# A change to a kernel

A Trainium2 kernel in Tile for eight cores. Each change is traced through the code before it is run; then its result is given, and at the end why.

## The inputs

From the reference program:

~~~python
D_MODEL = 1024
BATCH = 1
SEQ = 256
DEPTH = 2
GRID_W = 64
CTX_LEN = 256
N_HEADS = 8
N_KV_HEADS = 2
HEAD_DIM = 64
GROUP = N_HEADS // N_KV_HEADS
WINDOW = 128
BLOCK = 128
ROPE_BASE = 10000.0
ROPE_FREQS = HEAD_DIM // 4
CONF_W = 256
CONF_K = 31
SC_W = 256
SC_K = 3
FN_W = 256
FN_GROUPS = 4
FN_GROUP_W = FN_W // FN_GROUPS
N_BRANCH = 4
Q_W = N_HEADS * HEAD_DIM
KV_W = N_KV_HEADS * HEAD_DIM
IN_SIZES = (Q_W, KV_W, KV_W, 2 * CONF_W, SC_W, SC_W, SC_W, FN_W, N_BRANCH * D_MODEL)
IN_W = Q_W + 2 * KV_W + 2 * CONF_W + 3 * SC_W + FN_W + N_BRANCH * D_MODEL
D_FF = 2816
FFN_K = 3
EPS = 1e-6
NEG_INF = -1e30
kernel_name = "hybrid_parallel_mixer_dit_block"
_drawn_inputs = setup_float32
def setup_float32(seed: int = 0) -> dict:
    key = jax.random.key(0)
    ks = jax.random.split(key, 25)
    D = D_MODEL
    def nrm(k, shape, s):
        return jax.random.normal(k, shape, jnp.float32) * s
    return {
        "x": nrm(ks[0], (BATCH, SEQ, D), 1.0),
        "c": nrm(ks[1], (BATCH, D), 1.0),
        "ctx": nrm(ks[2], (BATCH, CTX_LEN, D), 1.0),
        "c_ctx": nrm(ks[3], (D,), 1.0),
        "w_ada": nrm(ks[4], (DEPTH, D, 6 * D), 0.5 * D ** -0.5),
        "b_ada": nrm(ks[5], (DEPTH, 6 * D), 0.02),
        "g_mix": 1.0 + nrm(ks[6], (DEPTH, D), 0.02),
        "w_in": nrm(ks[7], (DEPTH, D, IN_W), D ** -0.5),
        "attn_sink": nrm(ks[8], (DEPTH, N_HEADS), 1.0),
        "conf_dw_w": nrm(ks[9], (DEPTH, CONF_K, CONF_W), CONF_K ** -0.5),
        "conf_dw_b": nrm(ks[10], (DEPTH, CONF_W), 0.02),
        "conf_ln_g": 1.0 + nrm(ks[11], (DEPTH, CONF_W), 0.02),
        "conf_ln_b": nrm(ks[12], (DEPTH, CONF_W), 0.02),
        "sc_w": nrm(ks[13], (DEPTH, SC_K, SC_W), SC_K ** -0.5),
        "w_br_attn": nrm(ks[14], (DEPTH, Q_W, D), Q_W ** -0.5),
        "w_br_conf": nrm(ks[15], (DEPTH, CONF_W, D), CONF_W ** -0.5),
        "w_br_sconv": nrm(ks[16], (DEPTH, SC_W, D), SC_W ** -0.5),
        "w_br_fourier": nrm(ks[17], (DEPTH, FN_W, D), FN_W ** -0.5),
        "w_out": nrm(ks[18], (DEPTH, D, D), D ** -0.5),
        "g_ffn": 1.0 + nrm(ks[19], (DEPTH, D), 0.02),
        "w_up": nrm(ks[20], (DEPTH, D, 2 * D_FF), D ** -0.5),
        "ffn_dw_w": nrm(ks[21], (DEPTH, FFN_K, D_FF), FFN_K ** -0.5),
        "ffn_dw_b": nrm(ks[22], (DEPTH, D_FF), 0.02),
        "w_down": nrm(ks[23], (DEPTH, D_FF, D), D_FF ** -0.5),
        "g_final": 1.0 + nrm(ks[24], (D,), 0.02),
    }
def setup_float32(seed=0):
    import zlib
    import numpy as np
    out = dict(_drawn_inputs(seed))
    spreads = {}
    factors = {'ctx': 3.307,
     'g_mix': 4.827,
     'attn_sink': 8.0,
     'conf_dw_b': 64.0,
     'conf_ln_g': 200.0,
     'conf_ln_b': 200.0,
     'g_ffn': 20.199,
     'ffn_dw_b': 29.533,
     'g_final': 23.077}
    for name, (base, spread) in spreads.items():
        noise = np.random.default_rng([zlib.crc32(name.encode()), seed]).standard_normal(out[name].shape)
        drawn = base * np.exp(spread * noise) if base else spread * noise
        out[name] = __import__('jax').numpy.asarray(drawn.astype(out[name].dtype))
    for name, factor in factors.items():
        out[name] = (out[name] * factor).astype(out[name].dtype)
    return out
def setup_inputs():
    return {k: jnp.asarray(v).astype(jnp.bfloat16) for k, v in setup_float32(0).items()}
~~~

## The kernel

This version passes the check below. Parts that the changes do not touch are left out, as marked.

~~~python
import numpy as np
import ml_dtypes
from concourse import mybir
import concourse.bass as bass
bf = mybir.dt.bfloat16
f32 = mybir.dt.float32
i32 = mybir.dt.int32
AF = mybir.ActivationFunctionType
ALU = mybir.AluOpType
AX = mybir.AxisListType
E8 = ("core_a", "core_b", "hbm")
G = [list(range(8))]
EPS = 1e-6
C, X = 0, 1
def input_shard_spec():
    return {
        "c": (None, E8),
        "c_ctx": (E8,),
        "w_ada": (None, E8, None),
        "conf_dw_w": (None, None, E8),
        "conf_dw_b": (None, E8),
        "sc_w": (None, None, E8),
# ... lines 23 to 26 left out
        "w_br_conf": (None, None, E8),
        "w_br_sconv": (None, None, E8),
        "w_br_fourier": (None, None, E8),
        "w_out": (None, None, E8),
        "w_down": (None, E8, None),
    }
def const_tables():
    p = np.arange(128)
    ident = np.eye(128)
    perm = np.zeros((128, 128))
    for m in range(128):
        if m % 32 < 16:
            perm[m + 16, m] = -1.0
        else:
            perm[m - 16, m] = 1.0
    q, k = p[:, None], p[None, :]
    mask0 = np.where(k <= q, 0.0, -1e30)
    mask1 = np.where(k >= q, 0.0, -1e30)
    rep = (p[:, None] % 32 == np.arange(32)[None, :]).astype(float)
    t = np.arange(256)
    inv = 10000.0 ** (-np.arange(16) / 16.0)
    d = p % 64
    pos = np.where((d // 32 == 0)[:, None], (t // 64)[None, :], (t % 64)[None, :])
    ang = pos * inv[d % 16][:, None]
    s = np.arange(256)
    tok = 2 * np.pi * ((s[:, None] * s[None, :]) % 256) / 256.0
    ct = (np.cos(tok) / 16.0).reshape(2, 128, 256).transpose(1, 0, 2).reshape(128, 512)
    st = (np.sin(tok) / 16.0).reshape(2, 128, 256).transpose(1, 0, 2).reshape(128, 512)
    shared = np.concatenate(
        [ident, perm, mask0, mask1, rep, np.cos(ang), np.sin(ang), ct, st], axis=1
    )
    c = np.arange(64)
    per = np.zeros((8, 128, 72))
    for r in range(8):
        per[r, :, r] = 1.0
        a = 2 * np.pi * ((c[:, None] * (32 * (r % 2) + np.arange(32))[None, :]) % 64) / 64.0
        per[r, 0:64, 8:40] = np.cos(a) / 8.0
        per[r, 0:64, 40:72] = -np.sin(a) / 8.0
    return shared.astype(ml_dtypes.bfloat16), per.astype(ml_dtypes.bfloat16)
def kernel(tc, ins, outs):
    nc = tc.nc
    V, S, PE, GP, SP = nc.vector, nc.scalar, nc.tensor, nc.gpsimd, nc.sync
    sh_np, per_np = const_tables()
    sh_dram = nc.inline_tensor(sh_np, name="shared_consts")
    per_dram = nc.inline_tensor(per_np.reshape(8 * 128, 72), name="per_core_consts")
    pid = SP.partition_id()
    from contextlib import ExitStack
    with ExitStack() as es:
        W = es.enter_context(tc.sbuf_pool(name="weights", bufs=1))
        A = es.enter_context(tc.sbuf_pool(name="acts", bufs=1))
        T2 = es.enter_context(tc.sbuf_pool(name="temps", bufs=2))
        PS = es.enter_context(tc.psum_pool(name="psmm", bufs=4))
        PQ = es.enter_context(tc.psum_pool(name="pssm", bufs=4))
        uid = [0]
        def nm(base):
            uid[0] += 1
            return f"{base}{uid[0]}"
        def wt(shape, dt=bf, base="w", tag=None):
            n = nm(base)
            return W.tile(shape, dt, name=n, tag=tag if tag is not None else n)
        BUFS = {"h": 4, "yrc": 2, "yrs": 2, "yrf": 2, "yra": 2, "gate": 4, "ex8": 5, "pd": 1,
                "sr": 3, "us": 2, "ysc": 2, "yfn": 2, "ya": 2, "vt": 3, "qT": 2, "kT": 3, "m": 2, "gd": 2,
                "xsnd": 2, "msnd": 2, "ssnd": 2, "yconf": 2, "rb": 2, "s2": 2, "rs": 3}
        def at(shape, dt=bf, base="a"):
            n = nm(base)
            if base in BUFS:
                return A.tile(shape, dt, name=n, tag=base, bufs=BUFS[base])
            return A.tile(shape, dt, name=n, tag=n)
        ONE = ("mg1", "mg2", "mg12", "cxc", "csq", "dg", "gl", "xsq")
        def tt_(shape, dt, tag):
            return T2.tile(shape, dt, name=nm(tag), tag=tag, bufs=1 if tag in ONE else 2)
        def psum():
            return PS.tile([128, 512], f32, name=nm("ps"), tag="mm")
        def psq():
            return PQ.tile([128, 512], f32, name=nm("pq"), tag="sm")
        hist = []
        flow = {"depth": 0, "after": None}
        def load(out, in_):
            d = SP.dma_start(out=out, in_=in_)
            dep = mybir.DependencyInfo(mybir.DependencyClass.Sync, mybir.DependencyReason.DATA)
            if flow["depth"] and len(hist) >= flow["depth"]:
                tc.add_manual_dep(d.ins, hist[-flow["depth"]].ins.name, dep, reason="load window")
            if flow["after"] is not None:
                tc.add_manual_dep(d.ins, flow["after"].ins.name, dep, reason="load start")
                flow["after"] = None
            hist.append(d)
            return d
        def loada(out, in_):
            return S.dma_start(out=out, in_=in_)
        ccol = wt([128, 2])
        load(ccol[:, 0:1], ins["c"].rearrange("o p -> p o"))
        loada(ccol[:, 1:2], ins["c_ctx"].rearrange("(p o) -> p o", o=1))
        xt = [at([128, 2, 1024], bf, "h") for _ in range(2)]
        xo = [at([128, 2, 128], bf, "xo") for _ in range(2)]
        src = [ins["ctx"][0], ins["x"][0]]
        cst = wt([128, 2080])
        ident = cst[:, 0:128]
        ada0 = wt([128, 2048], tag="big2")
        loada(ada0[:], ins["w_ada"][0][:, 0:2048])
        load(cst[:, 0:128], sh_dram[:, 0:128])
        loada(xt[X][:], src[X].rearrange("(t p) d -> p t d", p=128))
        loada(xt[C][:], src[C].rearrange("(t p) d -> p t d", p=128))
        perm = cst[:, 128:256]
        masks = [cst[:, 256:384], cst[:, 384:512]]
        rep = cst[:, 512:544]
        cosr = cst[:, 544:800]
        sinr = cst[:, 800:1056]
        ct = cst[:, 1056:1568].rearrange("p (k t) -> p k t", k=2)
        st = cst[:, 1568:2080].rearrange("p (k t) -> p k t", k=2)
        rows_b = wt([96, 128])
        load(rows_b[:], ins["b_ada"].rearrange("l (i p) -> (l i) p", p=128))
        rows_g = wt([16, 128])
        rows_a = wt([24, 128])
        load(rows_g[:], ins["g_mix"].rearrange("l (k p) -> (l k) p", p=128))
        Win, Wgt, Wbr, Wo, Wup, Wdn = ([None, None] for _ in range(6))
        def load_in(l):
            w = ins["w_in"][l].rearrange("(k p) c -> p k c", p=128)
            Win[l] = wt([128, 8, 416], tag="Win")
            r32, r64 = pid * 32, pid * 64
            for o, n, off in (
                (0, 32, r32 + 1024), (32, 32, r32 + 768),
                (224, 64, r64), (288, 64, (pid // 4) * 64 + 512), (352, 64, (pid // 4) * 64 + 640),
                (96, 32, r32 + 1536), (64, 32, r32 + 1280),
                (192, 32, r32 + 1792), (128, 64, (pid // 2) * 64 + 2048),
            ):
                load(Win[l][:, :, o : o + n], w[:, :, bass.ds(off, n)])
                if l == 0 and o == 352:
                    load_small()
        def load_gt(l):
            w = ins["w_in"][l].rearrange("(k p) c -> p k c", p=128)
            Wgt[l] = wt([128, 8, 4, 128], tag="big0" if l else None)
            for i in (2, 3, 0, 1):
                for k in (0, 4):
                    load(Wgt[l][:, k : k + 4, i, :], w[:, k : k + 4, bass.ds(pid * 128 + 2304 + 1024 * i, 128)])
        rows_c = wt([16, 4, 32])
        rows_d = wt([8, 32])
        lnc = wt([128, 2, 2, 2])
        sinkb = wt([128, 2])
        per = wt([128, 72])
        rows_e = wt([8, 352])
        def load_small():
            for l in range(2):
                cw = ins["conf_dw_w"][l]
                load(rows_c[8 * l : 8 * l + 8, 0:3, :], cw[0:24].rearrange("(j i) c -> i j c", i=8))
                load(rows_c[8 * l : 8 * l + 7, 3, :], cw[24:31])
            load(rows_d[0:2, :], ins["conf_dw_b"][:, :])
            load(rows_d[2:8, :], ins["sc_w"].rearrange("l k c -> (l k) c"))
            load(sinkb[:], ins["attn_sink"].rearrange("l o -> (l o)").partition_broadcast(128))
            load(cst[:, 128:], sh_dram[:, 128:])
            load(per[:], per_dram[bass.ds(pid * 128, 128), :])
        def load_br(l):
            Wbr[l] = wt([128, 10, 128])
            Wo[l] = wt([128, 8, 128])
            load(Wbr[l][:, 4:6, :], ins["w_br_conf"][l].rearrange("(q h) c -> q h c", h=2))
            load(Wbr[l][:, 6:8, :], ins["w_br_sconv"][l].rearrange("(q h) c -> q h c", h=2))
            load(Wbr[l][:, 8:10, :], ins["w_br_fourier"][l].rearrange("(q h) c -> q h c", h=2))
            load(Wbr[l][:, 0:4, :], ins["w_br_attn"][l].rearrange("(q h) c -> q h c", h=4))
            load(Wo[l][:], ins["w_out"][l].rearrange("(k p) c -> p k c", p=128))
        def load_ffn(l):
            Wup[l] = wt([128, 8, 2, 352], tag="big1" if l else None)
            Wdn[l] = wt([128, 3, 1024], tag="big2" if l else None)
            w = ins["w_up"][l].rearrange("(k p) c -> p k c", p=128)
            for k in range(0, 8, 2):
                for v in range(2):
                    load(Wup[l][:, k : k + 2, v, :], w[:, k : k + 2, bass.ds(pid * 352 + 2816 * v, 352)])
            for j in range(3):
                n = 128 if j < 2 else 96
                load(Wdn[l][0:n, j, :], ins["w_down"][l][128 * j : 128 * j + n, :])
        V.memset(rows_c[:], 0.0)
        adar = [wt([128, 4096], tag="big0"), wt([128, 6144], tag="big1")]
        load_in(0)
        for s in (C, X):
            load(xo[s][:], src[s].rearrange("(t p) d -> p t d", p=128)[:, :, bass.ds(pid * 128, 128)])
        flow["depth"] = 3
        load_gt(0)
        for i in range(4):
            load(adar[0][:, 1024 * i : 1024 * i + 1024], ins["w_ada"][0][:, 2048 + 1024 * i : 3072 + 1024 * i])
        load(rows_a[0:16, :], ins["g_ffn"].rearrange("l (k p) -> (l k) p", p=128))
        load(rows_a[16:24, :], ins["g_final"].rearrange("(k p) -> k p", p=128))
        for i, nme in enumerate(("conf_ln_g", "conf_ln_b")):
            load(lnc[:, i, :, :], ins[nme].rearrange("l (q h) -> q l h", h=2))
        load(rows_e[0:6, :], ins["ffn_dw_w"].rearrange("l k c -> (l k) c"))
        load(rows_e[6:8, :], ins["ffn_dw_b"][:, :])
        load_br(0)
        load_ffn(0)
        flow["depth"] = 2
        for i in range(6):
            load(adar[1][:, 1024 * i : 1024 * i + 1024], ins["w_ada"][1][:, 1024 * i : 1024 * i + 1024])
        glu = [at([128, 264], bf, "glu") for _ in range(2)]
        cxb = [at([32, 258], bf, "cxb") for _ in range(2)]
        abf = [at([128, 3, 2, 258], bf, "abf") for _ in range(2)]
        stdz = [at([128, 2, 2], bf, "stdz") for _ in range(2)]
        for s in (C, X):
            V.memset(glu[s][:], 0.0)
            V.memset(cxb[s][:], 0.0)
            V.memset(abf[s][:], 0.0)
            V.memset(stdz[s][:], 0.0)
        ones = wt([128, 128])
        V.memset(ones[:], 1.0)
        onesf = wt([128, 128], f32)
        V.memset(onesf[:], 1.0)
        ones256 = wt([128, 128])
        V.memset(ones256[:], 1.0 / 256)
        ones256 = ones256[:]
# ... lines 231 to 247 left out
        def bcast_diag(y):
            dg = tt_([128, 2, 128], f32, "dg")
            for t in range(2):
                V.tensor_scalar(dg[:, t, :], identf[:], y[:, t : t + 1], None, ALU.mult)
            return dg
        def bcast_mm(dg):
            pb = psq()
            PE.matmul(pb[:, 0:256], lhsT=onesf[:], rhs=dg[:].rearrange("p t q -> p (t q)"), start=True, stop=True)
            return pb[:, 0:256]
        def exchange(stream, sends):
            with tc.collective(
                replica_groups=G, shared_outs=[d for d, _, _ in sends], sems=len(sends), stream=stream
            ) as cc:
                incs = []
                for (d, sr, kw), sem in zip(sends, cc.sems):
                    incs.append(cc.remote_dma_broadcast_einops(d, sr, remote_sem=sem, **kw))
                for (d, sr, kw), sem, inc in zip(sends, cc.sems, incs):
                    cc.wait_inc(sem, inc, acquire=[d])
        AG = dict(repeat="R p f -> S p R f")
        def AGP(h):
            return dict(repeat="R (p h) f -> S (R p) h f", sizes={"h": h})
        ET = mybir.EngineType
        es.enter_context(tc.manual_schedule(engines={ET.PE, ET.DVE, ET.Activation, ET.Pool}))
        th = tt_([128, 2], f32, "sil")
        S.activation(th[:], ccol[:], AF.Tanh, scale=0.5)
        hc_ = tt_([128, 2], f32, "silh")
        V.tensor_scalar(hc_[:], ccol[:], 0.5, None, ALU.mult)
        silc = wt([128, 2])
        V.scalar_tensor_tensor(silc[:], th[:], 1.0, hc_[:], ALU.add, ALU.mult)
        m0 = psq()
        for j in range(16):
            PE.matmul(m0[:, 2 * j : 2 * j + 2], lhsT=ada0[:, 128 * j : 128 * j + 128], rhs=silc[:], start=True, stop=True)
        m0s = at([128, 32], f32)
        V.tensor_copy(m0s[:], m0[:, 0:32])
# ... lines 282 to 291 left out
        for s in (X, C):
            ssq = tt_([128, 2], f32, "ssq")
            j0 = at([128, 1024], bf, "ex8")
            S.activation(j0[:], xt[s][:, 0, :], AF.Square, accum_out=ssq[:, 0:1])
            j1 = at([128, 1024], bf, "ex8")
            if s == X:
                V.scalar_tensor_tensor(j1[:], xt[s][:, 1, :], 1.0, xt[s][:, 1, :], ALU.mult, ALU.mult, accum_out=ssq[:, 1:2])
            else:
                S.activation(j1[:], xt[s][:, 1, :], AF.Square, accum_out=ssq[:, 1:2])
            _, y_ = rsqrt_cols(ssq[:], 2, 1.0 / 1024)
            dg0 = tt_([128, 2, 128], bf, "dg0")
            for t in range(2):
                V.tensor_scalar(dg0[:, t, :], ident, y_[:, t : t + 1], None, ALU.mult)
            for k2 in range(4):
                p = psum() if s == X else psq()
                pts_[s].append(p)
                for kk in range(2):
                    for t in range(2):
                        PE.matmul(
                            p[:, 256 * kk + 128 * t : 256 * kk + 128 * t + 128],
                            lhsT=xt[s][:, t, 128 * (2 * k2 + kk) : 128 * (2 * k2 + kk) + 128],
                            rhs=dg0[:, t, :], start=True, stop=True,
                        )
            if s == X:
                PE.matmul(colp[:, 0:96], lhsT=rows_b[:, :], rhs=ident[0:96, 0:96], start=True, stop=True)
                V.tensor_copy(bada[:], colp[:, 0:96])
                PE.matmul(colp[:, 96:112], lhsT=rows_g[:], rhs=ident[0:16, 0:16], start=True, stop=True)
                V.tensor_copy(gmixc[:], colp[:, 96:112])
        gmix = lambda l: gmixc[:, 8 * l : 8 * l + 8]
        m0f = wt([128, 32], f32)
        V.tensor_reduce(m0f[:], m0r[:].rearrange("p r j -> p j r"), AX.X, ALU.add)
        m0v = m0f[:].rearrange("p (i s) -> p s i", s=2)
        Amix = [[None, None], [None, None]]
        Bmix = [[None, None], [None, None]]
        Affn = [[None, None], [None, None]]
        gt1 = [[None, None], [None, None]]
        gt2 = [[None, None], [None, None]]
        Bb_mix, Bb_ffn = [None, None], [None, None]
        for s in (X, C):
            si = 1 - s
            b_ = wt([128, 8], f32)
            V.tensor_tensor(b_[:], m0v[:, si, 0:8], bada[:, 0:8], ALU.add)
            a_ = wt([128, 8], f32)
            V.scalar_tensor_tensor(a_[:], m0v[:, si, 8:16], 1.0, bada[:, 8:16], ALU.add, ALU.add)
            V.tensor_tensor(a_[:], a_[:], gmix(0), ALU.mult)
            Amix[0][s], Bmix[0][s] = a_, b_
        for s in (X, C):
            for k in range(8):
                p = pts_[s][k // 2][:, 256 * (k % 2) : 256 * (k % 2) + 256]
                a_, b_ = Amix[0][s][:, k : k + 1], Bmix[0][s][:, k : k + 1]
                if k % 2 == 0:
                    V.tensor_scalar(hT[0][s][:, k, :], p, a_, b_, ALU.mult, ALU.add)
                else:
                    S.activation(hT[0][s][:, k, :], p, AF.Identity, scale=a_, bias=b_)
        def load_xm(s):
            p = psq()
            for t in range(2):
                PE.matmul(p[:, 128 * t : 128 * t + 128], lhsT=xo[s][:, t, :], rhs=ident, start=True, stop=True)
            S.copy(xm[s][:], p[:, 0:256])
        cvc = wt([128, 16], f32)
        cdg = [wt([128, 8, 32]) for _ in range(2)]
        cdc = wt([32, 8], f32)
        sdg = wt([32, 6, 32])
        sinkf = wt([128, 2], f32)
        nsink = wt([128, 2], f32)
        onehot = per[:, 0:8]
        w2 = per[0:64, 8:72]
        def mk_cdg(l):
            V.tensor_tensor(
                cdg[l][:], rep.unsqueeze(1).broadcast_to([128, 8, 32]),
                cvc[:, 8 * l : 8 * l + 8].unsqueeze(2).broadcast_to([128, 8, 32]), ALU.mult,
            )
        def conv_params():
            cvp = psq()
            PE.matmul(cvp[:, 0:16], lhsT=rows_c[:].rearrange("i j c -> i (j c)"), rhs=ident[0:16, 0:16], start=True, stop=True)
            V.tensor_scalar(cvc[:], cvp[:, 0:16], 0.5, None, ALU.mult)
            mk_cdg(0)
            cdp = psq()
            PE.matmul(cdp[0:32, 0:8], lhsT=rows_d[:], rhs=ident[0:8, 0:8], start=True, stop=True)
            V.tensor_copy(cdc[:], cdp[0:32, 0:8])
            V.tensor_tensor(
                sdg[:], ident[0:32, 0:32].unsqueeze(1).broadcast_to([32, 6, 32]),
                cdc[:, 2:8].unsqueeze(2).broadcast_to([32, 6, 32]), ALU.mult,
            )
            V.tensor_copy(sinkf[:], sinkb[:])
            V.tensor_scalar(nsink[:], sinkb[:], -1.0, None, ALU.mult)
        def more_params():
            V.tensor_scalar(lnh[:], lnc[:].rearrange("p i l h -> p (i l h)"), 0.5, None, ALU.mult)
            colf = psq()
            PE.matmul(colf[:, 0:24], lhsT=rows_a[:, :], rhs=ident[0:24, 0:24], start=True, stop=True)
            V.tensor_copy(gfc24[:], colf[:, 0:24])
            ffp = psq()
            for j in range(3):
                n = 128 if j < 2 else 96
                PE.matmul(ffp[0:n, 8 * j : 8 * j + 8], lhsT=rows_e[:, 128 * j : 128 * j + n], rhs=ident[0:8, 0:8], start=True, stop=True)
            for j in range(3):
                n = 128 if j < 2 else 96
                V.tensor_scalar(ffc[0:n, j, :], ffp[0:n, 8 * j : 8 * j + 8], 0.5, None, ALU.mult)
        lnh = wt([128, 8], f32)
        gfc24 = wt([128, 24], f32)
        gffn = lambda l: gfc24[:, 8 * l : 8 * l + 8]
        gfin = gfc24[:, 16:24]
        ffc = wt([128, 3, 8], f32)
        fdg = [wt([128, 3, 3, 128]) for _ in range(2)]
        def mk_fdg(l):
            for j in range(3):
                n = 128 if j < 2 else 96
                for k in range(3):
                    V.tensor_scalar(fdg[l][0:n, j, k, 0:n], ident[0:n, 0:n], ffc[0:n, j, 3 * l + k : 3 * l + k + 1], None, ALU.mult)
        fbias = lambda l, j, n: ffc[0:n, j, 6 + l : 7 + l]
        full = wt([128, 2, 96], f32)
        def rest_mods(l):
            n, o = (32, 16) if l == 0 else (48, 48)
            mr = psq()
            for j in range(n):
                PE.matmul(mr[:, 2 * j : 2 * j + 2], lhsT=adar[l][:, 128 * j : 128 * j + 128], rhs=silc[:], start=True, stop=True)
            ms = at([128, 96], f32, "msnd")
            V.tensor_copy(ms[:, 0 : 2 * n], mr[:, 0 : 2 * n])
            mrr = at([128, 8, 2 * n], f32, "ex8")
            exchange("m", [(mrr[:], ms[:, 0 : 2 * n], AG)])
            mf = tt_([128, 96], f32, "mf")
            V.tensor_reduce(mf[:, 0 : 2 * n], mrr[:].rearrange("p r j -> p j r"), AX.X, ALU.add)
            V.tensor_tensor(
                full[:, :, o : o + n], mf[:, 0 : 2 * n].rearrange("p (i s) -> p s i", s=2),
                bada[:, o : o + n].unsqueeze(1).broadcast_to([128, 2, n]), ALU.add,
            )
            for v, dst in ((0, Bb_mix), (3, Bb_ffn)):
                if l == 0 and v == 0:
                    continue
                bb = wt([128, 8, 2])
                q = 48 * l + 8 * v
                V.tensor_copy(bb[:], full[:, :, q : q + 8].rearrange("p s k -> p k s"))
                dst[l] = bb
            for s in (C, X):
                si = 1 - s
                f = lambda v: full[:, si, 48 * l + 8 * v : 48 * l + 8 * v + 8]
                if l == 1:
                    a_ = wt([128, 8], f32)
                    V.scalar_tensor_tensor(a_[:], f(1), 1.0, gmix(1), ALU.add, ALU.mult)
                    Amix[1][s] = a_
                    if s == C:
                        continue
                a_ = wt([128, 8], f32)
                V.scalar_tensor_tensor(a_[:], f(4), 1.0, gffn(l), ALU.add, ALU.mult)
                Affn[l][s] = a_
                for v, dst, sc in ((2, gt1, 0.5), (5, gt2, 1.0)):
                    j_ = wt([128, 8], f32)
                    g_ = wt([128, 1], f32)
                    V.scalar_tensor_tensor(j_[:], f(v), sc, onehot, ALU.mult, ALU.mult, accum_out=g_[:])
                    dst[l][s] = g_
        def shift_rows(groups, bb, n):
            t = wt([2, n])
            o = 0
            for fn, wd in groups:
                p = psq()
                for k in range(8):
                    PE.matmul(p[0:2, 0:wd], lhsT=bb[:, k, :], rhs=fn(k), start=(k == 0), stop=(k == 7))
                S.copy(t[:, o : o + wd], p[0:2, 0:wd])
                o += wd
            return t
        def shift_ffn(l):
            return shift_rows([(lambda k: Wup[l][:, k, 0, :], 352), (lambda k: Wup[l][:, k, 1, :], 352)], Bb_ffn[l], 704)
        def shift_in(l):
            return shift_rows(
                [(lambda k: Win[l][:, k, :], 416), (lambda k: Wgt[l][:, k, :, :].rearrange("p g c -> p (g c)"), 512)],
                Bb_mix[l], 928,
            )
        class Late:
            pass
        def arrive(s, sr, xr, A_):
            h = at([128, 8, 256], bf, "h")
            for k in range(8):
                if k in (2, 4, 7):
                    S.activation(h[:, k, :], xr[:, k, :], AF.Identity, scale=A_[:, k : k + 1])
                else:
                    V.tensor_scalar(h[:, k, :], xr[:, k, :], A_[:, k : k + 1], None, ALU.mult)
            lt = Late()
            ssum = tt_([128, 2], f32, "ssum")
            V.tensor_reduce(ssum[:], sr[:].rearrange("p r t -> p t r"), AX.X, ALU.add)
            v, y = rsqrt_cols(ssum[:], 2, 1.0 / 1024)
            lt.y = y
            lt.dg = bcast_diag(y)
            V.tensor_tensor(stdz[s][:, :, 1 - s], v[:], y[:], ALU.mult)
            return h, lt
        def scales(s, lt):
            pb = bcast_mm(lt.dg)
            pr = psq()
            for t in range(2):
                PE.matmul(pr[0:2, 128 * t : 128 * t + 128], lhsT=stdz[s][:, t, :], rhs=ident, start=True, stop=True)
            s2 = at([2, 256], bf, "s2")
            S.copy(s2[:], pr[0:2, 0:256])
            rb = at([128, 256], f32, "rb")
            V.tensor_copy(rb[:], pb)
            lt.rb = rb
            lt.s2 = s2
        def proj(p, lhs, h, lt=None, wb=None):
            for k in range(8):
                PE.matmul(p, lhsT=lhs(k), rhs=h[:, k, :], start=(k == 0), stop=(k == 7 and lt is None))
            if lt is not None and wb is not None:
                PE.matmul(p, lhsT=wb, rhs=lt.s2[:], start=False, stop=True)
        kc_store = [None, None]
        vc_store = [None, None]
        def values(l, p, h, lt, wb):
            for t in range(2):
                o = p[:, 64 * t : 64 * t + 64]
                for k in range(8):
                    PE.matmul(o, lhsT=h[:, k, 128 * t : 128 * t + 128], rhs=Win[l][:, k, 352:416], start=(k == 0), stop=(k == 7 and lt is None))
                if lt is not None:
                    PE.matmul(o, lhsT=lt.s2[:, 128 * t : 128 * t + 128], rhs=wb[:, 352:416], start=False, stop=True)
            vt = at([128, 2, 64], bf, "vt")
            if lt is None:
                S.copy(vt[:].rearrange("p t c -> p (t c)"), p[:, 0:128])
            else:
                for t in range(2):
                    S.activation(vt[:, t, :], p[:, 64 * t : 64 * t + 64], AF.Identity, scale=lt.y[:, t : t + 1])
            return vt
        def gates(l, h, lt, wb, out):
            for a, b in ((2, 3), (0, 1)):
                p = psum()
                for i, g in enumerate((a, b)):
                    proj(p[:, 256 * i : 256 * i + 256], lambda k: Wgt[l][:, k, g, :], h, lt, wb[:, 416 + 128 * g : 544 + 128 * g] if lt else None)
                    if i == 0:
                        yield
                gt_ = at([128, 512], bf, "gate")
                if lt is None:
                    S.activation(gt_[:], p[:], AF.Tanh, scale=0.5)
                else:
                    gl = tt_([128, 512], f32, "gl")
                    V.tensor_tensor(
                        gl[:].rearrange("p (a t) -> p a t", a=2), p[:].rearrange("p (a t) -> p a t", a=2),
                        lt.rb[:].unsqueeze(1).broadcast_to([128, 2, 256]), ALU.mult,
                    )
                    S.activation(gt_[:], gl[:], AF.Tanh, scale=0.5)
                out.append(gt_)
                yield
        def local(l, s, yr, h, lt=None, wb=None):
            def late(p, n):
                if lt is None:
                    return p
                t = tt_([128, 256], f32, "lt1")
                V.tensor_tensor(t[0:n], p, lt.rb[0:n], ALU.mult)
                return t[0:n]
            def pj(d_, o, n):
                proj(d_, lambda k: Win[l][:, k, o : o + n], h, lt)
            def fin(d_, o, n):
                if lt is not None:
                    PE.matmul(d_, lhsT=wb[:, o : o + n], rhs=lt.s2[:], start=False, stop=True)
# ... lines 539 to 579 left out
            if s == C:
                kc_store[l], vc_store[l] = kT, vt
            yield
            if s == X:
                pr = psq()
# ... lines 585 to 596 left out
            exchange(f"c{s}", [(yr["conf"][:], us[:], AGP(2))])
            yield
            ya = at([64, 256], bf, "ya")
            keys = [(kc_store[l], vc_store[l], 0), (kc_store[l], vc_store[l], 1)]
# ... lines 601 to 614 left out
            for qb in range(2):
# ... lines 616 to 627 left out
                esks.append(esk)
            yield
            pf = psq()
            for t in range(2):
# ... lines 632 to 646 left out
            V.tensor_tensor(ysc[:], pc2[0:32, 0:256], bs, ALU.mult)
            yield
            n_ = 0
            for half, tab in ((0, ct), (1, st)):
# ... lines 651 to 665 left out
            S.copy(yfn[:], pf[0:32, 256:512])
            yield
            py = psq()
            for qb in range(2):
# ... lines 670 to 679 left out
            )
            yield
        def conf_norm(l, u, out):
            pm = psq()
# ... lines 684 to 689 left out
            S.activation(sq[:].rearrange("p h f -> p (h f)"), xc[:].rearrange("p h f -> p (h f)"), AF.Square)
            yield
            pv = psq()
            for t in range(2):
# ... lines 694 to 696 left out
            dg = bcast_diag(y_)
            yield
            pb = bcast_mm(dg)
            yc = at([128, 2, 256], bf, "yconf")
# ... lines 701 to 710 left out
            out.append(yc)
            yield
        def send_x(s, po, g, xr, sr):
            snd = at([128, 256], bf, "xsnd")
# ... lines 715 to 717 left out
            V.scalar_tensor_tensor(xm[s][:], po, g[:], xm[s][:], ALU.mult, ALU.add)
            yield
            pq = psq()
            for t in range(2):
# ... lines 722 to 724 left out
            exchange(s, [(xr[:], snd[:], AG), (sr[:], ss[:], AG)])
            yield
        def merge(l, s, yr, gts, xr, sr):
            ycs = []
            cn = conf_norm(l, yr["conf"], ycs)
            next(cn)
            yield
            next(cn)
            yield
            next(cn)
            z1 = psum()
            for h in range(2):
                PE.matmul(z1[:, 0:256], lhsT=Wbr[l][:, 6 + h, :], rhs=yr["sc"][:, h, :], start=(h == 0), stop=(h == 1))
            for h in range(2):
                PE.matmul(z1[:, 256:512], lhsT=Wbr[l][:, 8 + h, :], rhs=yr["fn"][:, h, :], start=(h == 0), stop=(h == 1))
            t1 = tt_([128, 512], f32, "mg1")
            V.scalar_tensor_tensor(t1[:], gts[0][:], 1.0, z1[:], ALU.add, ALU.mult)
            t12 = tt_([128, 256], f32, "mg12")
            V.tensor_tensor(t12[:], t1[:, 0:256], t1[:, 256:512], ALU.add)
            yield
            yc = ycs[0]
            z2 = psum()
            for h in range(4):
                PE.matmul(z2[:, 0:256], lhsT=Wbr[l][:, h, :], rhs=yr["attn"][:, h, :], start=(h == 0), stop=(h == 3))
            for h in range(2):
                PE.matmul(z2[:, 256:512], lhsT=Wbr[l][:, 4 + h, :], rhs=yc[:, h, :], start=(h == 0), stop=(h == 1))
            t2 = tt_([128, 512], f32, "mg2")
            V.scalar_tensor_tensor(t2[:, 0:256], gts[1][:, 0:256], 1.0, z2[:, 0:256], ALU.add, ALU.mult)
            V.tensor_tensor(t12[:], t12[:], t2[:, 0:256], ALU.add)
            V.scalar_tensor_tensor(t2[:, 256:512], gts[1][:, 256:512], 1.0, z2[:, 256:512], ALU.add, ALU.mult)
            m_ = at([128, 256], bf, "m")
            V.tensor_tensor(m_[:], t12[:], t2[:, 256:512], ALU.add)
            mr = at([128, 8, 256], bf, "ex8")
            exchange(s, [(mr[:], m_[:], AG)])
            yield
            po = psum()
            for k in range(8):
                PE.matmul(po[:, 0:256], lhsT=Wo[l][:, k, :], rhs=mr[:, k, :], start=(k == 0), stop=(k == 7))
            yield from send_x(s, po[:, 0:256], gt1[l][s], xr, sr)
        def ffn(l, s, xr_in, sr_in, wb, xr_out, sr_out):
            h, lt = arrive(s, sr_in, xr_in, Affn[l][s])
            gd = at([128, 3, 256], bf, "gd")
            ps = []
            def wcols(j):
                return 128 if j < 2 else 96
            def up(j):
                n = wcols(j)
                pair = [psum(), psum()]
                for v in range(2):
                    proj(pair[v][0:n, 0:256], lambda k: Wup[l][:, k, v, 128 * j : 128 * j + n], h, lt)
                ps.append(pair)
            def fin(j):
                n = wcols(j)
                for v in range(2):
                    p = ps[j][v][0:n, 0:256]
                    PE.matmul(p, lhsT=wb[:, 352 * v + 128 * j : 352 * v + 128 * j + n], rhs=lt.s2[:], start=False, stop=True)
                for v in range(2):
                    V.tensor_tensor(abf[s][0:n, j, v, 1:257], ps[j][v][0:n, 0:256], lt.rb[0:n], ALU.mult)
            def conv(j):
                n = 128 if j < 2 else 96
                pc = psq()
                for k in range(3):
                    PE.matmul(pc[0:n, 0:256], lhsT=fdg[l][0:n, j, k, 0:n], rhs=abf[s][0:n, j, 0, k : k + 256], start=(k == 0), stop=(k == 2))
                th = tt_([128, 256], f32, "th32")
                S.activation(th[0:n], pc[0:n, 0:256], AF.Tanh, bias=fbias(l, j, n))
                u = tt_([128, 256], f32, "v32")
                V.scalar_tensor_tensor(u[0:n], pc[0:n, 0:256], fbias(l, j, n), abf[s][0:n, j, 1, 1:257], ALU.add, ALU.mult)
                V.scalar_tensor_tensor(gd[0:n, j, :], th[0:n], 1.0, u[0:n], ALU.add, ALU.mult)
            up(0)
            up(1)
            yield
            scales(s, lt)
            fin(0)
            fin(1)
            up(2)
            conv(0)
            yield
            fin(2)
            conv(1)
            yield
            conv(2)
            yield
            pd = at([128, 8, 256], bf, "pd")
            for s2 in range(4):
                p = psum()
                for ss in range(2):
                    for j in range(3):
                        n = 128 if j < 2 else 96
                        S_ = 2 * s2 + ss
                        PE.matmul(
                            p[:, 256 * ss : 256 * ss + 256], lhsT=Wdn[l][0:n, j, 128 * S_ : 128 * S_ + 128],
                            rhs=gd[0:n, j, :], start=(j == 0), stop=(j == 2),
                        )
                dst = pd[:, 2 * s2 : 2 * s2 + 2, :].rearrange("p a f -> p (a f)")
                if s2 % 2 == 0:
                    V.tensor_copy(dst, p[:])
                else:
                    S.copy(dst, p[:])
            rc = at([128, 8, 256], bf, "ex8")
            exchange(s, [(rc[:], pd[:], dict(rearrange="R p S f -> S p R f"))])
            yield
            po = psum()
            for k in range(8):
                PE.matmul(po[:, 0:256], lhsT=ident, rhs=rc[:, k, :], start=(k == 0), stop=(k == 7))
            yield from send_x(s, po[:, 0:256], gt2[l][s], xr_out, sr_out)
        def ctx_kv(r2c, wb):
            hC, ltC = arrive(C, r2c[1], r2c[0], Amix[1][C])
            p = psum()
            proj(p[0:64, 0:256], lambda k: Win[1][:, k, 288:352], hC, ltC)
            yield
            scales(C, ltC)
            PE.matmul(p[0:64, 0:256], lhsT=wb[:, 288:352], rhs=ltC.s2[:], start=False, stop=True)
            kc1 = at([64, 256], bf, "kT")
            V.tensor_tensor(kc1[:], p[0:64, 0:256], ltC.rb[0:64], ALU.mult)
            vc1 = values(1, psum(), hC, ltC, wb)
            kc_store[1], vc_store[1] = kc1, vc1
            yield
        def mk_yr():
            return {
                "conf": at([128, 2, 256], bf, "yrc"),
                "sc": at([128, 2, 256], bf, "yrs"),
                "fn": at([128, 2, 256], bf, "yrf"),
                "attn": at([128, 4, 256], bf, "yra"),
            }
        mx_ = lambda: (at([128, 8, 256], bf, "ex8"), at([128, 8, 2], f32, "sr"))
        def go(*gens):
            for g in gens:
                next(g, None)
        yrs = [mk_yr() for _ in range(2)]
        g0 = [[], []]
        lX = local(0, X, yrs[X], hT[0][X])
        lC = local(0, C, yrs[C], hT[0][C])
        gX = gates(0, hT[0][X], None, None, g0[X])
        gC = gates(0, hT[0][C], None, None, g0[C])
        go(lX)
        conv_params()
        go(lC, lX, lC, lX, gX, lC, lX, gX, lX, lC, lX, lC, gX, lC, gX)
        more_params()
        load_xm(X)
        load_xm(C)
        rX, rC = mx_(), mx_()
        mX = merge(0, X, yrs[X], g0[X], *rX)
        mC = merge(0, C, yrs[C], g0[C], *rC)
        go(mX, gC, mX, gC)
        mk_fdg(0)
        go(mX, gC, mX)
        rest_mods(0)
        go(gC, mC, mX, mC)
        load_in(1)
        load_gt(1)
        go(mX, mC)
        wbf0 = shift_ffn(0)
        go(mC)
        rest_mods(1)
        load_ffn(1)
        load_br(1)
        qX, qC = mx_(), mx_()
        fX = ffn(0, X, rX[0], rX[1], wbf0, *qX)
        go(mC, fX, mC, fX, fX, fX, fX)
        fC = ffn(0, C, rC[0], rC[1], wbf0, *qC)
        go(fC, fC, fX, fC, fX, fC)
        mk_fdg(1)
        mk_cdg(1)
        wbi1 = shift_in(1)
        go(fC)
        hX, ltX = arrive(X, qX[1], qX[0], Amix[1][X])
        yr1 = mk_yr()
        g1 = []
        lX = local(1, X, yr1, hX, ltX, wbi1)
        gX = gates(1, hX, ltX, wbi1, g1)
        go(lX, fC, lX, fC)
        wbf1 = shift_ffn(1)
        kv = ctx_kv(qC, wbi1)
        go(gX, kv, gX, kv, lX, gX, lX, gX, lX, lX)
        r3 = mx_()
        r4 = mx_()
        mX = merge(1, X, yr1, g1, *r3)
        go(mX, mX, mX, mX, mX, mX)
        fX = ffn(1, X, r3[0], r3[1], wbf1, *r4)
        go(fX, fX, fX, fX, fX)
        gfd = wt([128, 8, 128])
        for k in range(8):
            V.tensor_scalar(gfd[:, k, :], ident, gfin[:, k : k + 1], None, ALU.mult)
        go(fX, fX)
        ssum = tt_([128, 2], f32, "ssum")
        ot = at([128, 2, 1024], bf, "h")
        ps = []
        for t in range(2):
            for hf in range(2):
                p = psum()
                for kk in range(4):
                    k = 4 * hf + kk
                    PE.matmul(p[:, 128 * kk : 128 * kk + 128], lhsT=r4[0][:, k, 128 * t : 128 * t + 128], rhs=gfd[:, k, :], start=True, stop=True)
                ps.append(p)
        V.tensor_reduce(ssum[:], r4[1][:].rearrange("p r t -> p t r"), AX.X, ALU.add)
        _, y_ = rsqrt_cols(ssum[:], 2, 1.0 / 1024)
        for t in range(2):
            for hf in range(2):
                dst = ot[:, t, 512 * hf : 512 * hf + 512]
                if hf == 0:
                    V.tensor_scalar(dst, ps[2 * t + hf][:], y_[:, t : t + 1], None, ALU.mult)
                else:
                    S.activation(dst, ps[2 * t + hf][:], AF.Identity, scale=y_[:, t : t + 1])
            SP.dma_start(out=outs[0][0, 128 * t : 128 * t + 128, :], in_=ot[:, t, :])
~~~

## The check

Each version is built for the chip and then run in the instruction-level simulator with its race detector on. The run must end, and the outputs must be finite and agree with the reference within bounds. A version can fail by a data race, a semaphore race, a deadlock, NaN or inf, wrong values, a read of memory that it has not written, or a refusal by the build. The simulator fills memory that was never written with NaN and refuses most reads of bytes that still belong to an earlier tile. Tile gives a tile its slot at its first write; tiles of one tag take their slots in the order in which the code first writes them, while other ready work may be reordered; a deadlock over slots is found when the kernel is built.

## Change 1, to the kernel above

~~~diff
--- before.py
+++ after.py
@@ -114,18 +114,23 @@
         def loada(out, in_):
             return S.dma_start(out=out, in_=in_)
         ccol = wt([128, 2])
-        load(ccol[:, 0:1], ins["c"].rearrange("o p -> p o"))
-        loada(ccol[:, 1:2], ins["c_ctx"].rearrange("(p o) -> p o", o=1))
         xt = [at([128, 2, 1024], bf, "h") for _ in range(2)]
         xo = [at([128, 2, 128], bf, "xo") for _ in range(2)]
         src = [ins["ctx"][0], ins["x"][0]]
         cst = wt([128, 2080])
         ident = cst[:, 0:128]
         ada0 = wt([128, 2048], tag="big2")
-        loada(ada0[:], ins["w_ada"][0][:, 0:2048])
+        rows_b = wt([96, 128])
+        rows_g = wt([16, 128])
+        rows_a = wt([24, 128])
+        loada(xt[X][:], src[X].rearrange("(t p) d -> p t d", p=128))
+        load(ccol[:, 0:1], ins["c"].rearrange("o p -> p o"))
+        load(ccol[:, 1:2], ins["c_ctx"].rearrange("(p o) -> p o", o=1))
+        load(ada0[:], ins["w_ada"][0][:, 0:2048])
         load(cst[:, 0:128], sh_dram[:, 0:128])
-        loada(xt[X][:], src[X].rearrange("(t p) d -> p t d", p=128))
-        loada(xt[C][:], src[C].rearrange("(t p) d -> p t d", p=128))
+        load(rows_b[:], ins["b_ada"].rearrange("l (i p) -> (l i) p", p=128))
+        load(rows_g[:], ins["g_mix"].rearrange("l (k p) -> (l k) p", p=128))
+        load(xt[C][:], src[C].rearrange("(t p) d -> p t d", p=128))
         perm = cst[:, 128:256]
         masks = [cst[:, 256:384], cst[:, 384:512]]
         rep = cst[:, 512:544]
@@ -133,11 +138,6 @@
         sinr = cst[:, 800:1056]
         ct = cst[:, 1056:1568].rearrange("p (k t) -> p k t", k=2)
         st = cst[:, 1568:2080].rearrange("p (k t) -> p k t", k=2)
-        rows_b = wt([96, 128])
-        load(rows_b[:], ins["b_ada"].rearrange("l (i p) -> (l i) p", p=128))
-        rows_g = wt([16, 128])
-        rows_a = wt([24, 128])
-        load(rows_g[:], ins["g_mix"].rearrange("l (k p) -> (l k) p", p=128))
         Win, Wgt, Wbr, Wo, Wup, Wdn = ([None, None] for _ in range(6))
         def load_in(l):
             w = ins["w_in"][l].rearrange("(k p) c -> p k c", p=128)
@@ -409,6 +409,7 @@
             V.tensor_copy(ms[:, 0 : 2 * n], mr[:, 0 : 2 * n])
             mrr = at([128, 8, 2 * n], f32, "ex8")
             exchange("m", [(mrr[:], ms[:, 0 : 2 * n], AG)])
+            yield
             mf = tt_([128, 96], f32, "mf")
             V.tensor_reduce(mf[:, 0 : 2 * n], mrr[:].rearrange("p r j -> p j r"), AX.X, ALU.add)
             V.tensor_tensor(
@@ -439,6 +440,7 @@
                     g_ = wt([128, 1], f32)
                     V.scalar_tensor_tensor(j_[:], f(v), sc, onehot, ALU.mult, ALU.mult, accum_out=g_[:])
                     dst[l][s] = g_
+            yield
         def shift_rows(groups, bb, n):
             t = wt([2, n])
             o = 0
@@ -856,34 +858,36 @@
         lC = local(0, C, yrs[C], hT[0][C])
         gX = gates(0, hT[0][X], None, None, g0[X])
         gC = gates(0, hT[0][C], None, None, g0[C])
-        go(lX)
-        conv_params()
-        go(lC, lX, lC, lX, gX, lC, lX, gX, lX, lC, lX, lC, gX, lC, gX)
-        more_params()
-        load_xm(X)
-        load_xm(C)
         rX, rC = mx_(), mx_()
         mX = merge(0, X, yrs[X], g0[X], *rX)
         mC = merge(0, C, yrs[C], g0[C], *rC)
-        go(mX, gC, mX, gC)
+        go(lX)
+        conv_params()
+        go(lC, lX, gX, lX, gX, lC, lX)
+        more_params()
+        go(lX, gX, lX)
+        load_xm(X)
+        md = rest_mods(0)
+        go(md, mX, lC, mX, lC, gX)
+        go(mX, lC, mX, lC)
         mk_fdg(0)
-        go(mX, gC, mX)
-        rest_mods(0)
-        go(gC, mC, mX, mC)
+        go(md)
+        wbf0 = shift_ffn(0)
+        go(gC, mX)
+        flow["after"] = None
         load_in(1)
         load_gt(1)
-        go(mX, mC)
-        wbf0 = shift_ffn(0)
-        go(mC)
-        rest_mods(1)
+        load_xm(C)
+        go(gC, mX, mC, gC, mC, gC)
+        qX, qC = mx_(), mx_()
+        fX = ffn(0, X, rX[0], rX[1], wbf0, *qX)
+        md = rest_mods(1)
+        go(md, mC, mC, fX, fX, fX, mC, fX)
         load_ffn(1)
         load_br(1)
-        qX, qC = mx_(), mx_()
-        fX = ffn(0, X, rX[0], rX[1], wbf0, *qX)
-        go(mC, fX, mC, fX, fX, fX, fX)
+        go(mC, fX, md)
         fC = ffn(0, C, rC[0], rC[1], wbf0, *qC)
         go(fC, fC, fX, fC, fX, fC)
-        mk_fdg(1)
         mk_cdg(1)
         wbi1 = shift_in(1)
         go(fC)
@@ -893,9 +897,11 @@
         lX = local(1, X, yr1, hX, ltX, wbi1)
         gX = gates(1, hX, ltX, wbi1, g1)
         go(lX, fC, lX, fC)
+        mk_fdg(1)
+        kv = ctx_kv(qC, wbi1)
+        go(gX, gX, kv, kv, lX, gX, lX, gX, lX)
         wbf1 = shift_ffn(1)
-        kv = ctx_kv(qC, wbi1)
-        go(gX, kv, gX, kv, lX, gX, lX, gX, lX, lX)
+        go(lX)
         r3 = mx_()
         r4 = mx_()
         mX = merge(1, X, yr1, g1, *r3)
~~~

### Trace

1. The diff, hunk by hunk.
 - Start-up loads: `xt[X]` stays on the Activation queue. `c_ctx`, `ada0` (tag `big2`) and `xt[C]` move from `loada` to `load`; `rows_b` and `rows_g` are loaded earlier, and `rows_a` is only declared earlier.
 - The old `rows_*` lines are removed.
 - `rest_mods` gets a `yield` after `exchange("m", ...)` and one at its end, so it becomes a generator. It touches `mr` (tag `sm`), `msnd`, `mrr` (tag `ex8`, 5 slots), `full` and the `gt1/gt2/Affn/Amix/Bb_*` lists.
 - Layer 0 driver: the order of `lX, lC, gX, gC, mX, mC, fX`, `more_params`, `load_xm`, `shift_ffn(0)`, `load_in/gt(1)` and `load_ffn/br(1)` is rewritten; `flow["after"] = None` is added.
 - Layer 1 driver: `mk_fdg(1)` and `shift_ffn(1)` move later; `gX, kv, gX, kv` becomes `gX, gX, kv, kv`.

2. Start-up loads. The destinations and sources are the same slices as before. `ccol[:, 0:1]` and `ccol[:, 1:2]` are disjoint. A plain copy is legal on SP: the Trainium skill's DMA page gives plain transfers to SP or ACT alike. `rows_a` is still filled after `load_gt(0)`, before any reader. Four more entries enter `hist`, but `flow["depth"]` is 0 there, so no dependency is made. The first depth-3 load is in `load_gt(0)` and looks back at loads already issued. Readers `silc`, `m0` and `xt[s]` all follow in code. Closed.

3. `rest_mods` as a generator: is any call left that never runs its body? Both old calls are replaced: `md = rest_mods(0)` with `go(md, mX, ...)` and `go(md)`; `md = rest_mods(1)` with `go(md, mC, ...)` and `go(mC, fX, md)`. Each gets two `next` calls, enough to reach the final `yield`. The second runs the reduce and fills the lists. Rebinding `md` happens after the first is finished. Closed.

4. Trips of `local`. The printed yields are six: after `kc_store`, after the `c{s}` exchange, after `esks`, after `ysc`, after `yfn`, at the end. The old layer 0 calls give lX 6 and lC 6, agreeing with that, so the left-out spans hold no further yield that is needed.
 New order: lX1, conv_params, lC1, lX2, gX1, lX3, gX2, lC2, lX4, more_params, lX5, gX3, lX6, load_xm(X), md1, mX1, lC3, mX2, lC4, gX4, mX3, lC5, mX4, lC6. Totals 6 and 6.
 Does lX3 read `kc_store[0]` unset? `kc_store[l], vc_store[l] = kT, vt` runs in lC1, before lX3. Closed.

5. `merge` trips: 1, 2 (conf_norm), 3 (`z1`, needs `gts[0]`), 4 (`z2`, needs `gts[1]`, writes `mr`), 5 (`po`, needs `gt1`), 6 (`send_x` exchange).
 - mX1 comes after lX6, so all `yrs[X]` parts that lX sends are traced. mX3 reads `lnh` after `more_params`.
 - `gates` appends on its steps 2 and 4. gX4 precedes mX3 and mX4.
 - mX5 is in `go(gC, mX)`, after `go(md)` set `gt1[0][X]`; the argument is evaluated only on that trip.
 - gC1 there; then `go(gC, mX, mC, gC, mC, gC)`: gC2, mX6, mC1, gC3, mC2, gC4. `go(md, mC, mC, fX, fX, fX, mC, fX)`: md1, mC3, mC4, fX1, fX2, fX3, mC5, fX4. Then mC6, fX5, md2.
 - mC1 follows lC6. mC3/mC4 follow gC4. mC5 needs `xm[C]`, written by `load_xm(C)` earlier.
 Closed.

6. Other names read by the moved code. `rest_mods(0)` part two uses `gffn(0)` from `gfc24`, filled in `more_params` before; `onehot` comes from `per`, loaded in `load_small`. `shift_ffn(0)` reads `Bb_ffn[0]`, assigned in the preceding `go(md)`. fX1 reads `Affn[0][X]` from the same call and `rX`, sent in mX6. `mk_fdg(0)` precedes fX2's `conv(0)`. `shift_in(1)` reads `Bb_mix[1]` after md2. Closed.

7. Weight tags with one slot. `Wgt[1]` (`big0`) replaces `adar[0]`, whose last reads are the `mr` matmuls in md1 of layer 0; `load_gt(1)` stands later. `Wup[1]` (`big1`) replaces `adar[1]`, read in `rest_mods(1)` part one, before `load_ffn(1)`. `Wdn[1]` (`big2`) replaces `ada0`, read at `m0`. Could the depth-2 load window cross a slot wait? Each load depends only on earlier loads, and each slot release on earlier code; no backward edge. Setting `flow["after"]` to None only drops an optional edge. Closed.

8. `ex8`, 5 slots, under program order on the compute engines. First writes after the four `j` tiles: mrr0, mrX, rX, mrr1, mrC, rC, rcX, then the unchanged continuation. Last reads: mrr0 at md2, mrX at mX5, rX at fX1, mrC at mC5, mrr1 at md2 of layer 1.
 At mrr0 the `j` tiles are past their writers. At rX nothing older is unread. At mrC: rX, mrr1, mrC live, 3. At rC: mrr1, rC live. At rcX: mrr1, rC, rcX, 3 of 5. mrr1 is released right after. No tile waits for a reader that comes later. Closed.

9. One-slot temporaries. `dg` is written by conf_norm trip 2 or by `arrive`, and read on trip 3 or in `scales`. mX2, lC4, gX4, mX3: no writer between. mC2, gC4, md1, mC3: none. fX1, fX2: adjacent. kv1, kv2: adjacent now. `cxc` is possibly alive from mX1 to mX3, and mC1 is later. `mg12` runs mX3 to mX4 with only lC5 between; mC3 and mC4 are adjacent. `xsq` in `send_x` (partly left out): mX5..mX6 and mC5..mC6 have no other `send_x` between. Closed.

10. PSUM `mm`, 4 tiles. fX1 takes all four (`up(0)`, `up(1)`) and fX2 frees them in `fin` before `up(2)`. Is another `mm` tile held at fX1? gC4, mC3 and mC4 are complete, so none. No `psum()` lies between fX1 and fX2. fX2 holds two until fX3, adjacent. gC1 holds one across mX5, which takes one: 2 of 4.

11. PSUM `sm`, 4 tiles. `pf` is held from lX4 to lX5, with `more_params` adding `colf` and `ffp` one after the other, both evacuated there. lC4 to lC5 holds `pf` while mX3 takes the one from `bcast_mm`. conf_norm is partly left out; even with `pm` held over a yield, the printed uses stay within 4. md1's `mr` is copied at once. Closed on the printed lines.

12. Layer 1. `kv` runs after fC7, whose exchange fills `qC`: `go(lX, fC, lX, fC)` completes fC6 and fC7. kv2 sets `kc_store[1]` before lX3. lX gets 2+3+1 = 6. gX gets 4, before mX3. `mk_fdg(1)` and `shift_ffn(1)` both precede `ffn(1, X, ...)`; `Wup[1]` and `Bb_ffn[1]` exist. `shift_ffn(1)` falls between lX5 and lX6, when `pf` is already copied. `gates` holds no half-finished tile over kv now. Closed.

13. Exchanges. Every core runs the same code order, and each send stands before its own wait: `cc.remote_dma_broadcast_einops` then `cc.wait_inc(sem, inc, acquire=[d])`. `mrr` is read only after that wait; moving the read behind a `yield` lengthens the life but removes no wait. The `m` stream keeps its order: layer 0, then layer 1. `ms` has 2 slots, and a send precedes reuse. Other streams also keep their own order. Closed.

14. Weighing. No fault was found on the printed lines. The riskiest new access is mrr1 held in `ex8` from before mC3 until after rcX is written; step 8's count of 3 live tiles out of 5 closes it. What remains uncertain is the left-out part of `local` and whether it keeps PSUM across the longer gap from lC2 to lC3. The forecast is a pass.

Verdict before the run: it passes the check (chance of passing: 84 in 100).

### Result

The version passed the check.

## Why change 1 passed

A near version deadlocked:

~~~text
concourse.bass_interp.DeadlockException: Deadlock detected!
Tile ps285_1270 (needed by I-1271, InstMatmult from kernel.py::750) is waiting for a slot of tag 'mm' of pool 'psmm' (bufs=4); all of that tag's slots are held by ps281_1234, ps282_1235, ps283_1252, ps284_1253.
If the tiles on a line above must be live at the same time, raise bufs= for their tag or give some of them another tag.
Core 0, ins I-1272, InstMatmult from kernel.py::750 deadlocked waiting for instruction I-1271, InstMatmult from kernel.py::750 to start in instruction I-1272
[cut]
~~~

From that version to this one:

~~~diff
--- before.py
+++ after.py
@@ -883,5 +883,5 @@
         fX = ffn(0, X, rX[0], rX[1], wbf0, *qX)
         md = rest_mods(1)
-        go(md, mC, fX, mC, fX, fX, mC, fX)
+        go(md, mC, mC, fX, fX, fX, mC, fX)
         load_ffn(1)
         load_br(1)
~~~

The tightest place is tag `mm`, `bufs=4`. Step one of `ffn` runs `up(0)` and `up(1)`; each makes `pair = [psum(), psum()]`, so four tiles fill the tag. They are released only after `fin(0)` and `fin(1)` in the next step. `tc.manual_schedule` covers PE, so its matmuls stay in code order.

The passing line `go(md, mC, mC, fX, fX, fX, mC, fX)` runs both merge steps first. `z1` and `z2` are consumed by vector instructions within their own steps, before `fX` takes the four slots. The second `fX` follows at once and drains them; the third drains `up(2)`. The last `mC` there then finds a slot for `po`.

The near version wrote `go(md, mC, fX, mC, fX, fX, mC, fX)`, putting the `z2` step between `up` and `fin`. Its message fits: `ps281` to `ps284` are the two pairs, and `ps285_1270`, needed by matmul I-1271, is `z2`. The consecutive numbers confirm this, since `scales` would first have created `pq` tiles. The `z2` matmul waits for a slot whose release needs `fin` matmuls queued behind it on PE. The rule is slot count plus program order, from the code and the message.

On a chip. No chip run of this version is shown, and a pass in the simulator leaves that open.

The trace in hindsight. The forecast was right. Step 10 decided it: four `mm` tiles at the first `fX`, both `mC` steps complete, and "No `psum()` lies between fX1 and fX2". Step 14 named `mrr1` in `ex8` as the riskiest access; the near version's run points to `mm` instead.

Step 2 is false in "Four more entries enter `hist`". Three loads move to `load`: `c_ctx`, `ada0` and `xt[C]`; `xt[X]` stays on `loada`. The conclusion stands, as `flow["depth"]` is still 0. Step 7 says that setting `flow["after"]` to None drops an optional edge; on the printed lines it is None already, so nothing is dropped there.

Step 5's claim that mX3 "reads `lnh`" rests on left-out lines, as do parts of steps 4, 9 and 11. The pass settles step 14's doubt about PSUM kept from lC2 to lC3 for the simulator.

To carry over. When generator steps are reordered under a manual schedule, count the PSUM tiles of each tag held across every yield, and check that no step placed before the draining step asks for one more than `bufs`.
